# A change to a kernel

A Trainium2 kernel in Tile. Each change is traced through the code before it is run; then its result is given, and at the end why.

## The inputs

From the reference program:

~~~python
D_MODEL = 2048
BATCH = 1
SEQ = 128
DEPTH = 2
DEC_BATCH = 1
DEC_SEQ = 256
PAST_LEN = 128
GRID_W = 64
HEAD_DIM = 128
ROPE_QUARTER = HEAD_DIM // 4
ROPE_THETA = 10000.0
NORM_EPS = 1e-6
Q_BLOCK = 128
A_HEADS = 8
A_DK = 128
A_DV = 128
A_CHUNK = 32
A_W = A_HEADS * A_DV
B_HEADS = 8
B_KV_HEADS = 2
B_GROUP = B_HEADS // B_KV_HEADS
B_W = B_HEADS * HEAD_DIM
C_HEADS = 16
C_KV_HEADS = 4
C_GROUP = C_HEADS // C_KV_HEADS
C_W = C_HEADS * HEAD_DIM
WINDOW = 128
L0_SIZES = (A_HEADS * A_DK, A_HEADS * A_DK, A_HEADS * A_DK, A_W, A_W,
            B_W, B_KV_HEADS * HEAD_DIM, B_KV_HEADS * HEAD_DIM, B_W)
L0_IN = 3 * A_HEADS * A_DK + 2 * A_W + 2 * B_W + 2 * B_KV_HEADS * HEAD_DIM
L1_SIZES = (C_W, C_KV_HEADS * HEAD_DIM, C_KV_HEADS * HEAD_DIM, C_W)
L1_IN = 2 * C_W + 2 * C_KV_HEADS * HEAD_DIM
kernel_name = "hybrid_hgrn2_axialgqa_swa_prefix_dit_step"
_drawn_inputs = setup_inputs
def setup_inputs(seed: int = 0) -> dict:
    key = jax.random.key(seed)
    ks = jax.random.split(key, 32)
    D = D_MODEL
    def nrm(k, shape, s):
        return jax.random.normal(k, shape, jnp.float32) * s
    return {
        "x_prompt": nrm(ks[0], (BATCH, SEQ, D), 1.0),
        "x_sample": nrm(ks[1], (DEC_BATCH, DEC_SEQ, D), 1.0),
        "state_l0_hgrn": nrm(ks[2], (DEC_BATCH, 2, A_HEADS, A_DK, A_DV), 0.5),
        "cache_l0_k": nrm(ks[3], (DEC_BATCH, PAST_LEN, B_KV_HEADS, HEAD_DIM), 1.0),
        "cache_l0_v": nrm(ks[4], (DEC_BATCH, PAST_LEN, B_KV_HEADS, HEAD_DIM), 1.0),
        "cache_l1_k": nrm(ks[5], (DEC_BATCH, PAST_LEN, C_KV_HEADS, HEAD_DIM), 1.0),
        "cache_l1_v": nrm(ks[6], (DEC_BATCH, PAST_LEN, C_KV_HEADS, HEAD_DIM), 1.0),
        "c": nrm(ks[7], (DEC_BATCH, D), 1.0),
        "c_ctx": nrm(ks[8], (D,), 1.0),
        "lb_gamma": nrm(ks[9], (DEPTH + 1, 2, A_HEADS * A_DK), 0.1),
        "l0_norm": 1.0 + nrm(ks[10], (D,), 0.1),
        "l0_w_mod": nrm(ks[11], (D, 3 * D), D ** -0.5),
        "l0_b_mod": nrm(ks[12], (3 * D,), 0.02),
        "l0_w_in": nrm(ks[13], (D, L0_IN), D ** -0.5),
        "l0_w_out": nrm(ks[14], (A_W + B_W, D), (A_W + B_W) ** -0.5),
        "l0_a_onorm": 1.0 + nrm(ks[15], (A_DV,), 0.1),
        "l0_b_qnorm": 1.0 + nrm(ks[16], (HEAD_DIM,), 0.1),
        "l0_b_knorm": 1.0 + nrm(ks[17], (HEAD_DIM,), 0.1),
        "l1_norm": 1.0 + nrm(ks[18], (D,), 0.1),
        "l1_w_mod": nrm(ks[19], (D, 3 * D), D ** -0.5),
        "l1_b_mod": nrm(ks[20], (3 * D,), 0.02),
        "l1_w_in": nrm(ks[21], (D, L1_IN), D ** -0.5),
        "l1_w_out": nrm(ks[22], (C_W, D), C_W ** -0.5),
        "l1_c_qnorm": 1.0 + nrm(ks[23], (HEAD_DIM,), 0.1),
        "l1_c_knorm": 1.0 + nrm(ks[24], (HEAD_DIM,), 0.1),
        "l1_c_sink": nrm(ks[25], (C_HEADS,), 0.5),
    }
def setup_inputs(seed=0):
    import zlib
    import numpy as np
    out = dict(_drawn_inputs(seed))
    spreads = {}
    factors = {'state_l0_hgrn': 22.838,
     'cache_l0_k': 3.755,
     'cache_l0_v': 3.163,
     'l0_b_qnorm': 8.0,
     'l1_c_qnorm': 8.0,
     'l1_c_sink': 8.0}
    for name, (base, spread) in spreads.items():
        noise = np.random.default_rng([zlib.crc32(name.encode()), seed]).standard_normal(out[name].shape)
        drawn = base * np.exp(spread * noise) if base else spread * noise
        out[name] = jnp.asarray(drawn.astype(out[name].dtype))
    for name, factor in factors.items():
        out[name] = (out[name] * factor).astype(out[name].dtype)
    return out
~~~

## The kernel

This version passes the check below.

~~~python
from contextlib import ExitStack
import concourse.bass as bass
import concourse.tile as tile
from concourse import mybir
from concourse._compat import with_exitstack
F32 = mybir.dt.float32
F32R = mybir.dt.float32r
U8 = mybir.dt.uint8
AF = mybir.ActivationFunctionType
ALU = mybir.AluOpType
AX = mybir.AxisListType
P = 128
D = 2048
KT = D // P
T = 384
EPS = 1e-6
NEG = -1e30
BOOST = 100000
LATER = 0
RATE = 1.7
RATE1 = 0.7
RATE2 = 0.4
ON_PE = (0, 4, 1, 5)
START = ((0, 1), (1, 2), (2, 4), (4, 8), (8, 12), (12, 16))
C_ID, C_ONE, C_SCAN, C_SEL, C_ALL = 0, 128, 256, 640, 646
C_COS, C_SIN, C_ALL2 = 0, 256, 512
@with_exitstack
def trunk_kernel(ctx: ExitStack, tc: tile.TileContext, I, O):
    nc = tc.nc
    PSUM = bass.MemoryType.PSUM
    cpool = ctx.enter_context(tc.tile_pool(name="cpool", bufs=1))
    wpool = ctx.enter_context(tc.tile_pool(name="wpool", bufs=1))
    hpool = ctx.enter_context(tc.tile_pool(name="hpool", bufs=1))
    tpool = ctx.enter_context(tc.tile_pool(name="tpool", bufs=1))
    mpool = ctx.enter_context(tc.tile_pool(name="mpool", bufs=1))
    psm = ctx.enter_context(tc.tile_pool(name="psm", bufs=4, space=PSUM))
    psx = ctx.enter_context(tc.tile_pool(name="psx", bufs=4, space=PSUM))
    uid = [0]
    def nm(s):
        uid[0] += 1
        return f"{s}_{uid[0]}"
    def px():
        return psx.tile([P, 512], F32, tag="px", name=nm("px"))
    def t6(tag, dt=F32):
        return tpool.tile([P, 1536], dt, tag=f"t{tag}", name=nm(f"t{tag}"))
    def small(n, tag="sm", bufs=3):
        return mpool.tile([P, n], F32, tag=f"{tag}{n}", name=nm(tag), bufs=bufs)
    queue, due = [], []
    def later(n, f):
        while len(due) <= n:
            due.append([])
        due[n].append(f)
    def step():
        if due:
            for f in due.pop(0):
                f()
        while queue:
            try:
                next(queue[0])
                return
            except StopIteration:
                queue.pop(0)
    def drain():
        while queue or due:
            step()
    ct = cpool.tile([P, C_ALL], F32, name="ct")
    nc.sync.dma_start(ct, I["consts"])
    mk = cpool.tile([P, 4 * P], U8, name="mk")
    mkf = t6("K")[:, 0:4 * P]
    nc.scalar.dma_start(mkf, I["masks"])
    nc.vector.tensor_copy(mk, mkf)
    ident = ct[:, C_ID:C_ID + P]
    ones = ct[:, C_ONE:C_ONE + P]
    one1 = ct[:, C_ONE:C_ONE + 1]
    scanm = ct[:, C_SCAN:C_SCAN + T]
    sel, sel4 = ct[:, C_SEL:C_SEL + 2], ct[:, C_SEL + 2:C_SEL + 6]
    m_ge, m_le, m_gt, m_lt = (mk[:, i * P:(i + 1) * P] for i in range(4))
    nhalf = cpool.tile([P, 48], F32, name="nhalf")
    nc.vector.memset(nhalf, -0.5)
    def load_x(tag, g, eng):
        t = t6(tag).rearrange("p (b c) -> p b c", b=3)
        cs = slice(g * 512, (g + 1) * 512)
        eng.dma_start(t[:, 0, :], I["x_prompt"][0, :, cs])
        eng.dma_start(t[:, 1:3, :], I["x_sample"][0, :, cs].rearrange("(b p) c -> p b c", p=P))
        return t
    xs = [load_x("ABCD"[g], g, nc.sync) for g in range(4)]
    rowa = mpool.tile([P, P], F32, tag="p512", bufs=2, name="rowa")
    rowb = mpool.tile([P, P], F32, tag="p512", bufs=2, name="rowb")
    nc.scalar.dma_start(rowb[0:16, :], I["c_ctx"].rearrange("(k p) -> k p", p=P))
    nc.scalar.dma_start(rowb[16:32, :], I["c"][0].rearrange("(k p) -> k p", p=P))
    nc.scalar.dma_start(rowb[32:80, :], I["lb_gamma"].rearrange("i d (h p) -> (i d h) p", p=P))
    for l in range(2):
        nc.scalar.dma_start(rowa[64 * l:64 * l + 16, :], I[f"l{l}_norm"].rearrange("(k p) -> k p", p=P))
        nc.scalar.dma_start(rowa[64 * l + 16:64 * l + 64, :], I[f"l{l}_b_mod"].rearrange("(k p) -> k p", p=P))
    pt = px()
    nc.tensor.transpose(pt[:, 0:80], rowb[0:80, :], ident[0:80, 0:80])
    nc.tensor.transpose(pt[:, 128:256], rowa, ident)
    par = cpool.tile([P, 256], F32, name="par")
    nc.vector.tensor_copy(par[:, 0:80], pt[:, 0:80])
    nc.vector.tensor_copy(par[:, 128:256], pt[:, 128:256])
    gcol = [par[:, 128 + 64 * l:128 + 64 * l + 16] for l in range(2)]
    bcol = [par[:, 128 + 64 * l + 16:128 + 64 * l + 64] for l in range(2)]
    cs32 = cpool.tile([P, KT * 32], F32, name="cs32").rearrange("p (k c) -> p k c", k=KT)
    nc.vector.memset(cs32, 0.0)
    th = small(32)
    nc.scalar.activation(th, par[:, 0:32], AF.Tanh, scale=0.5)
    nc.vector.scalar_tensor_tensor(out=th, in0=th, scalar=1.0, in1=par[:, 0:32], op0=ALU.add, op1=ALU.mult)
    csil = cpool.tile([P, KT, 2], F32, name="csil")
    thv = th.rearrange("p (c k) -> p k c", c=2)
    nc.vector.tensor_scalar(out=csil, in0=thv, scalar1=0.5, scalar2=None, op0=ALU.mult)
    nc.vector.tensor_copy(cs32[:, :, 0:2], csil)
    lbg = par[:, 32:80].rearrange("p (i c) -> p i c", i=3)
    lbm = small(16)
    nc.vector.tensor_tensor(out=lbm, in0=lbg[:, 0], in1=lbg[:, 1], op=ALU.max)
    nc.vector.tensor_tensor(out=lbm, in0=lbm, in1=lbg[:, 2], op=ALU.max)
    lbe = mpool.tile([P, 3, 16], F32, tag="lbe", name="lbe")
    nc.vector.tensor_tensor(out=lbe, in0=lbg, in1=lbm.unsqueeze(1).broadcast_to([P, 3, 16]), op=ALU.subtract)
    nc.scalar.activation(lbe, lbe, AF.Exp)
    lbs = small(16)
    nc.vector.tensor_tensor(out=lbs, in0=lbe[:, 0], in1=lbe[:, 1], op=ALU.add)
    nc.vector.tensor_tensor(out=lbs, in0=lbs, in1=lbe[:, 2], op=ALU.add)
    lb = cpool.tile([P, 16], F32, name="lb")
    nc.vector.reciprocal(lbs, lbs)
    nc.vector.tensor_tensor(out=lb, in0=lbe[:, 0], in1=lbs, op=ALU.mult)
    onh = cpool.tile([P, P], F32, name="onh")
    nc.scalar.dma_start(onh, I["l0_a_onorm"].partition_broadcast(P))
    nc.vector.tensor_scalar(out=onh, in0=onh, scalar1=0.5, scalar2=None, op0=ALU.mult)
    nsink = cpool.tile([P, 16], F32, name="nsink")
    nc.scalar.dma_start(nsink, I["l1_c_sink"].partition_broadcast(P))
    sink = cpool.tile([P, 16], F32, name="sink")
    nc.vector.tensor_copy(sink, nsink)
    nc.vector.tensor_scalar(out=nsink, in0=nsink, scalar1=-1.0, scalar2=None, op0=ALU.mult)
    def swap(out, a, b):
        for i in range(2):
            nc.vector.tensor_tensor(out=out[..., i, :], in0=a[..., 1 - i, :], in1=b[..., i, :], op=ALU.mult)
    def quart(ap):
        return ap.rearrange("p (a two q) -> p a two q", two=2, q=32)
    def rope_tables(w, cosb, sinb):
        wb = apool.tile([P, P], F32, tag=f"wb_{w[-5:]}", name=nm("wb"))
        nc.gpsimd.dma_start(wb, I[w].partition_broadcast(P))
        cw = apool.tile([P, 2, P], F32, tag=f"cw_{w[-5:]}", name=nm("cw"))
        sw = apool.tile([P, 2, P], F32, tag=f"sw_{w[-5:]}", name=nm("sw"))
        for b in range(2):
            nc.vector.tensor_tensor(out=cw[:, b], in0=cosb[:, b], in1=wb, op=ALU.mult)
            swap(quart(sw[:, b]), quart(wb), quart(sinb[:, b]))
        return wb, cw, sw
    modc = [cpool.tile([P, 48, 2], F32, name=f"modc{l}") for l in range(2)]
    acol = [cpool.tile([P, KT, 2], F32, name=f"acol{l}") for l in range(2)]
    def w_view(w, k0, nk, c0, n=512):
        return w[k0 * P:(k0 + nk) * P, c0:c0 + n].rearrange("(k p) c -> p k c", p=P)
    def mod_cols(l, k0, nk, cp):
        like = (lambda a: a.rearrange("p (h b) c -> p h b c", h=2)) if len(cp.shape) == 4 else (lambda a: a)
        nc.vector.tensor_tensor(
            out=like(modc[l][:, k0:k0 + nk, :]), in0=cp,
            in1=like(bcol[l][:, k0:k0 + nk].unsqueeze(2).broadcast_to([P, nk, 2])), op=ALU.add)
        if KT <= k0 < 2 * KT:
            q = slice(k0 - KT, k0 - KT + nk)
            nc.vector.scalar_tensor_tensor(
                out=acol[l][:, q, :], in0=modc[l][:, k0:k0 + nk, :], scalar=1.0,
                in1=gcol[l][:, q].unsqueeze(2).broadcast_to([P, nk, 2]), op0=ALU.add, op1=ALU.mult)
    def mod_pe(l, k0, nk, tag, bufs, lag=False):
        n = nk * P
        k8 = 8 // nk
        ps = px()
        raws = []
        def products(i):
            for j in range(k8):
                kt = k8 * i + j
                nc.tensor.matmul(ps[32 * (j % 4):32 * (j % 4) + 32, 0:n], lhsT=cs32[:, kt, :], rhs=raws[i][:, j],
                                 start=(kt < 4), stop=(kt >= KT - 4))
        for i in range(2 * nk):
            raw = wpool.tile([P, k8, n], F32, tag=tag, bufs=bufs, name=nm("mraw"))
            nc.sync.dma_start(raw, w_view(I[f"l{l}_w_mod"], k8 * i, k8, k0 * P, n))
            raws.append(raw)
            if not lag:
                products(i)
            elif i:
                products(i - 1)
            if i < 2 * nk - 1:
                yield
        if lag:
            yield 0
            products(2 * nk - 1)
        ev = mpool.tile([P, 512], F32, tag="t2", bufs=3, name=nm("ev"))
        nc.scalar.copy(ev[:, 0:n], ps[:, 0:n])
        if lag:
            yield 0
        cp = px()
        for b in range(nk):
            nc.tensor.matmul(cp[:, 2 * b:2 * b + 2], lhsT=ev[:, b * P:b * P + P], rhs=sel, start=True, stop=True)
        mod_cols(l, k0, nk, cp[:, 0:2 * nk].rearrange("p (k c) -> p k c", c=2))
        yield
    def mod_acc(l, grp):
        w = I[f"l{l}_w_mod"]
        acc = mpool.tile([P, 2, 512], F32, tag="acc", name=nm("acc"))
        for k2 in range(8):
            raw = wpool.tile([P, 2, 512], F32, tag="mraw", bufs=2, name=nm("mraw"))
            nc.sync.dma_start(raw, w_view(w, 2 * k2, 2, grp * 512))
            for j in range(2):
                for c in range(2):
                    s = csil[:, 2 * k2 + j, c:c + 1]
                    if k2 == 0 and j == 0:
                        nc.vector.tensor_scalar(out=acc[:, c], in0=raw[:, j], scalar1=s, scalar2=None, op0=ALU.mult)
                    else:
                        nc.vector.scalar_tensor_tensor(out=acc[:, c], in0=raw[:, j], scalar=s, in1=acc[:, c],
                                                       op0=ALU.mult, op1=ALU.add)
            yield 0 if k2 == 7 else None
        return acc
    def mod_dve(l, grp):
        acc = yield from mod_acc(l, grp)
        ps = px()
        for j in range(4):
            nc.tensor.matmul(ps[32 * j:32 * j + 32, 0:256], lhsT=ones[:, 0:32],
                             rhs=acc[:, j % 2, 256 * (j // 2):256 * (j // 2) + 256], start=True, stop=True)
        ev = mpool.tile([P, 512], F32, tag="t2", bufs=3, name=nm("ev"))
        nc.scalar.copy(ev[:, 0:256], ps[:, 0:256])
        yield 0
        cp = px()
        for b in range(2):
            nc.tensor.matmul(cp[:, 4 * b:4 * b + 4], lhsT=ev[:, b * P:b * P + P], rhs=sel4, start=True, stop=True)
        mod_cols(l, 4 * grp, 4, cp[:, 0:8].rearrange("p (b h c) -> p h b c", b=2, h=2))
        yield
    gates = {}
    def mod_gate(l, g, tag):
        acc = yield from mod_acc(l, 8 + g)
        bb = mpool.tile([P, 512], F32, tag="t2", bufs=3, name=nm("bb"))
        c0 = 2 * D + 512 * g
        nc.gpsimd.dma_start(bb, I[f"l{l}_b_mod"][c0:c0 + 512].partition_broadcast(P))
        gb = t6(tag)[:, 0:1024].rearrange("p (c n) -> p c n", c=2)
        for c in range(2):
            ps = px()
            nc.tensor.matmul(ps, lhsT=ones, rhs=acc[:, c], start=True, stop=True)
            nc.vector.tensor_tensor(out=gb[:, c], in0=ps, in1=bb, op=ALU.add)
        gates[l, g] = gb
        yield
    def mod_any(l, grp):
        if grp in ON_PE:
            yield from mod_pe(l, 4 * grp, 2, "mraw", 2, True)
            yield from mod_pe(l, 4 * grp + 2, 2, "mraw", 2, True)
        else:
            yield from mod_dve(l, grp)
    background = []
    pump_state = [0.0, 0.0]
    def unit():
        while background:
            try:
                next(background[0])
                return
            except StopIteration:
                background.pop(0)
    def pump():
        pump_state[0] += pump_state[1]
        while pump_state[0] >= 1.0:
            unit()
            pump_state[0] -= 1.0
    def finish(key):
        while key not in gates and background:
            unit()
    def w_pieces(w, c0, q):
        for k2 in range(2):
            kt = 4 * q + 2 * k2
            with tc.high_priority(BOOST):
                raw = wpool.tile([P, 2, 512], F32, tag="raw", bufs=5, name=nm("raw"))
                nc.sync.dma_start(raw, w_view(w, kt, 2, c0))
                hi = wpool.tile([P, 2, 512], F32R, tag="whi", bufs=2, name=nm("whi"))
                nc.scalar.copy(hi, raw)
                lo = wpool.tile([P, 2, 512], F32R, tag="wlo", bufs=2, name=nm("wlo"))
                nc.vector.tensor_tensor(out=lo, in0=raw, in1=hi.bitcast(F32), op=ALU.subtract)
            yield kt, hi, lo
    def group(w, c0, hq, fm, after=None):
        nt = 4 if fm else 3
        ps = [psm.tile([P, 512], F32, tag="mm", name=nm("mm")) for _ in range(nt)]
        for q in range(4):
            hh, hl = hq[q]
            for kt, hi, lo in w_pieces(w, c0, q):
                for c in range(nt):
                    cs = slice(c * P, c * P + P)
                    for k in range(2):
                        kq = kt + k - 4 * q
                        if fm:
                            ops = ((hi[:, k, cs], hh[:, kq]), (hi[:, k, cs], hl[:, kq]), (lo[:, k, cs], hh[:, kq]))
                        else:
                            ops = ((hh[:, kq, cs], hi[:, k]), (hh[:, kq, cs], lo[:, k]), (hl[:, kq, cs], hi[:, k]))
                        for i, (a, b) in enumerate(ops):
                            nc.tensor.matmul(ps[c][:, 0:T] if fm else ps[c], lhsT=a, rhs=b,
                                             start=(kt + k == 0 and i == 0), stop=(kt + k == KT - 1 and i == 2))
                step()
                pump()
            if after is not None:
                after(q)
        return ps
    def group_a(w, c0, hq, after=None):
        return group(w, c0, hq, True, after)
    def group_b(w, c0, hq, after=None):
        return group(w, c0, hq, False, after)
    def hq_tiles(q):
        return [hpool.tile([P, 4, T], F32R, tag=f"h{s}{q}", name=nm(f"h{s}{q}")) for s in ("h", "l")]
    def sum_sq(ss, x, g):
        for b in range(3):
            junk = mpool.tile([P, 512], F32, tag="t2", bufs=3, name=nm("junk"))
            nc.scalar.activation(junk, x[:, b, :], AF.Square, accum_out=ss[:, b, g:g + 1])
    def turn_x(x, xt, copy):
        for k in range(4):
            ps = px()
            for b in range(3):
                nc.tensor.transpose(ps[:, b * P:b * P + P], x[:, b, k * P:k * P + P], ident)
            copy(xt[:, k, :], ps[:, 0:T])
    def rpow(out, ss, n, eps):
        nc.vector.tensor_scalar(out=out, in0=ss, scalar1=1.0 / n, scalar2=eps, op0=ALU.mult, op1=ALU.add)
        nc.gpsimd.tensor_tensor(out=out, in0=out, in1=nhalf[:, 0:out.shape[1]], op=ALU.pow)
    def rstd_row(ss):
        r = small(3)
        nc.vector.tensor_reduce(out=r, in_=ss, axis=AX.X, op=ALU.add)
        rpow(r, r, D, EPS)
        dg = mpool.tile([P, 3, P], F32, tag="t2", bufs=3, name=nm("dg"))
        for b in range(3):
            nc.vector.tensor_scalar(out=dg[:, b], in0=ident, scalar1=r[:, b:b + 1], scalar2=None, op0=ALU.mult)
        ps = px()
        nc.tensor.matmul(ps[:, 0:T], lhsT=ones, rhs=dg.rearrange("p b t -> p (b t)"), start=True, stop=True)
        rb = mpool.tile([P, T], F32, tag="rb", name=nm("rb"))
        nc.scalar.copy(rb, ps[:, 0:T])
        return rb
    CT = ((0, slice(0, P)), (1, slice(P, T)))
    def modulate(l, q, xt, rb, hq=None, ks=range(4)):
        hh, hl = hq_tiles(q) if hq is None else hq
        for k in ks:
            kt = 4 * q + k
            t = mpool.tile([P, T], F32, tag="ht", bufs=2, name=nm("ht"))
            for c, s in CT:
                a, b = acol[l][:, kt, c:c + 1], modc[l][:, kt, c:c + 1]
                nc.vector.scalar_tensor_tensor(out=t[:, s], in0=xt[:, k, s], scalar=a, in1=rb[:, s],
                                               op0=ALU.mult, op1=ALU.mult)
                nc.scalar.activation(hh[:, k, s], t[:, s], AF.Identity, bias=b)
                nc.vector.scalar_tensor_tensor(out=hl[:, k, s], in0=t[:, s], scalar=b,
                                               in1=hh[:, k, s].bitcast(F32), op0=ALU.add, op1=ALU.subtract)
        return hh, hl
    def split(dst, k, src):
        nc.scalar.copy(dst[0][:, k], src)
        nc.vector.tensor_tensor(out=dst[1][:, k], in0=src, in1=dst[0][:, k].bitcast(F32), op=ALU.subtract)
    RS = 1.0 / P
    def k_prep(l, kv, kh, vv, tabs, pool, ck, cv):
        wb, cw, sw = tabs
        n = kh * P
        ss = small(3 * kh)
        for b in range(3):
            for h in range(kh):
                junk = mpool.tile([P, 512], F32, tag="t2", bufs=3, name=nm("junk"))
                nc.scalar.activation(junk[:, 0:P], kv[:, b, h * P:h * P + P], AF.Square,
                                     accum_out=ss[:, b * kh + h:b * kh + h + 1])
        rpow(ss, ss, P, EPS)
        kc = pool.tile([P, 768], F32, tag="p", bufs=2, name=nm("ck"))
        nc.gpsimd.dma_start(kc[:, 0:n], ck[0].rearrange("s h d -> s (h d)"))
        for b in range(3):
            k3 = kv[:, b, 0:n].rearrange("p (h d) -> p h d", d=P)
            rb = ss[:, b * kh:(b + 1) * kh].unsqueeze(2).broadcast_to([P, kh, P])
            if b == 0:
                nc.vector.tensor_tensor(out=k3, in0=k3, in1=rb, op=ALU.mult)
                nc.vector.tensor_tensor(out=k3, in0=k3, in1=wb.unsqueeze(1).broadcast_to([P, kh, P]), op=ALU.mult)
            else:
                rope(kv[:, b, 0:n], kh, cw[:, b - 1], sw[:, b - 1])
                nc.vector.tensor_tensor(out=k3, in0=k3, in1=rb, op=ALU.mult)
        nc.gpsimd.dma_start(O[f"k{l}"][0].rearrange("s h d -> s (h d)"), kv[:, 0, 0:n])
        nc.gpsimd.dma_start(O[f"v{l}"][0].rearrange("s h d -> s (h d)"), vv[:, 0, :])
        kT = pool.tile([P, 4, 512], F32, tag="kT", name=nm("kT"))
        for h in range(kh):
            ps = px()
            for i, src in enumerate((kv[:, 1, :], kv[:, 2, :], kc, kv[:, 0, :])):
                nc.tensor.transpose(ps[:, i * P:i * P + P], src[:, h * P:h * P + P], ident)
            nc.scalar.copy(kT[:, h], ps)
        vc = pool.tile([P, 512], F32, tag="cv", name=nm("cv"))
        nc.gpsimd.dma_start(vc[:, 0:n], cv[0].rearrange("s h d -> s (h d)"))
        vs = [vv[:, 1, :], vv[:, 2, :], vc, vv[:, 0, :]]
        return kT, vs
    def rope(x, nh, cw, sw):
        x3 = x.rearrange("p (h d) -> p h d", d=P)
        t2 = mpool.tile([P, 512], F32, tag="t2", bufs=3, name=nm("t2"))
        xv = x.rearrange("p (h a two q) -> p h a two q", h=nh, two=2, q=32)
        tv = t2[:, 0:nh * P].rearrange("p (h a two q) -> p h a two q", h=nh, two=2, q=32)
        sv = sw.rearrange("p (a two q) -> p a two q", two=2, q=32).unsqueeze(1).broadcast_to([P, nh, 2, 2, 32])
        for i in range(2):
            nc.vector.tensor_tensor(out=tv[:, :, :, i, :], in0=xv[:, :, :, 1 - i, :], in1=sv[:, :, :, i, :], op=ALU.mult)
        nc.vector.tensor_tensor(out=x3, in0=x3, in1=cw.unsqueeze(1).broadcast_to([P, nh, P]), op=ALU.mult)
        nc.vector.tensor_tensor(out=x, in0=x, in1=t2[:, 0:nh * P], op=ALU.add)
    def q_prep(qr, tabs, tag):
        wb, cw, sw = tabs
        rs = small(12, "rs", 4)
        for b in range(3):
            for h in range(4):
                junk = mpool.tile([P, 512], F32, tag="t2", bufs=3, name=nm("junk"))
                nc.scalar.activation(junk[:, 0:P], qr[:, b, h * P:h * P + P], AF.Square,
                                     accum_out=rs[:, 4 * b + h:4 * b + h + 1])
        rpow(rs, rs, 1.0, P * EPS)
        nrs = small(12, "nrs", 4)
        nc.vector.tensor_scalar(out=nrs, in0=rs, scalar1=-1.0, scalar2=None, op0=ALU.mult)
        q3 = qr[:, 0, :].rearrange("p (h d) -> p h d", d=P)
        nc.vector.tensor_tensor(out=q3, in0=q3, in1=wb.unsqueeze(1).broadcast_to([P, 4, P]), op=ALU.mult)
        for b in (1, 2):
            rope(qr[:, b, :], 4, cw[:, b - 1], sw[:, b - 1])
        qT = t6(tag).rearrange("p (b c) -> p b c", b=3)
        for b in range(3):
            ps = px()
            for h in range(4):
                nc.tensor.transpose(ps[:, h * P:h * P + P], qr[:, b, h * P:h * P + P], ident)
            nc.scalar.copy(qT[:, b], ps)
        return qT, rs, nrs
    def attend(l, g, units, qT, rs, nrs, kT, vs, oT, pool, pttags):
        def scores(b, hs, ptt):
            n = P if b == 0 else T
            nh = len(hs)
            i = 4 * b + hs[0]
            p = pool.tile([P, 768], F32, tag="p", bufs=2, name=nm("p"))[:, 0:nh * n].rearrange("p (h k) -> p h k", h=nh)
            mx, nb, sm = (small(nh, t, 4) for t in ("mx", "nb", "sum"))
            ss = []
            if b == 0:
                s = px()
                for j, h in enumerate(hs):
                    nc.tensor.matmul(s[:, j * P:j * P + P], lhsT=qT[:, b, h * P:h * P + P],
                                     rhs=kT[:, g, 3 * P:4 * P], start=True, stop=True)
                    ss.append(s[:, j * P:j * P + P])
                nc.vector.tensor_reduce(out=mx, in_=s.rearrange("p (h k) -> p h k", h=4), axis=AX.X, op=ALU.max)
            else:
                for j, h in enumerate(hs):
                    s = px()
                    nc.tensor.matmul(s[:, 0:n], lhsT=qT[:, b, h * P:h * P + P], rhs=kT[:, g, 0:n], start=True, stop=True)
                    if l == 1:
                        nc.vector.copy_predicated(s[:, P:2 * P] if b == 1 else s[:, 0:P], m_gt if b == 1 else m_lt, neg)
                    nc.vector.tensor_reduce(out=mx[:, j:j + 1], in_=s[:, 0:n], axis=AX.X, op=ALU.max)
                    ss.append(s[:, 0:n])
            nc.vector.tensor_tensor(out=nb, in0=mx, in1=nrs[:, i:i + nh], op=ALU.mult)
            if l == 1:
                sk = slice(4 * g + hs[0], 4 * g + hs[0] + nh)
                nc.vector.tensor_tensor(out=nb, in0=nb, in1=nsink[:, sk], op=ALU.min)
            for j in range(nh):
                nc.scalar.activation(p[:, j], ss[j], AF.Exp, bias=nb[:, j:j + 1], scale=rs[:, i + j:i + j + 1],
                                     accum_out=sm[:, j:j + 1])
            if l == 1:
                nc.vector.tensor_tensor(out=nb, in0=nb, in1=sink[:, sk], op=ALU.add)
                nc.scalar.activation(nb, nb, AF.Exp)
                nc.vector.tensor_tensor(out=sm, in0=sm, in1=nb, op=ALU.add)
            nc.vector.tensor_scalar(out=sm, in0=sm, scalar1=2.0, scalar2=None, op0=ALU.mult)
            nc.vector.reciprocal(sm, sm)
            for j in range(nh):
                nc.scalar.activation(p[:, j], p[:, j], AF.Copy, scale=sm[:, j:j + 1])
            later(0, lambda: turn(b, hs, p, ptt))
            if hs[-1] == 3:
                later(1, lambda: values(b, ptt))
        def turn(b, hs, p, ptt):
            if b == 0:
                pp = px()
                for j in range(4):
                    nc.tensor.transpose(pp[:, j * P:j * P + P], p[:, j], ident)
                nc.scalar.copy(ptt[:, 0], pp)
                return
            for j, h in enumerate(hs):
                pp = px()
                for k in range(3):
                    nc.tensor.transpose(pp[:, k * P:k * P + P], p[:, j, k * P:k * P + P], ident)
                nc.scalar.copy(ptt[:, :, h * P:h * P + P], pp[:, 0:T].rearrange("p (k c) -> p k c", c=P))
        def values(b, ptt):
            ks = (3,) if b == 0 else (0, 1, 2)
            o = px()
            for j, kb in enumerate(ks):
                nc.tensor.matmul(o, lhsT=vs[kb][:, g * P:g * P + P], rhs=ptt[:, j], start=(j == 0), stop=(j == len(ks) - 1))
            nc.scalar.copy(oT[:, :, b * P:b * P + P], o.rearrange("p (h t) -> p h t", h=4))
        for b in units:
            ptt = t6(pttags[b % 2]).rearrange("p (k c) -> p k c", k=3)
            for hs in ((0, 1, 2, 3),) if b == 0 else ((0, 1), (2, 3)):
                scores(b, hs, ptt)
                yield
    def gate_fm(ps, out):
      with tc.high_priority(BOOST):
        nc.scalar.activation(out, ps, AF.Tanh, scale=0.5)
        nc.vector.scalar_tensor_tensor(out=out, in0=out, scalar=1.0, in1=ps, op0=ALU.add, op1=ALU.mult)
    ss0 = mpool.tile([P, 3, 4], F32, tag="ssx", name="ss0")
    xT = []
    for g in range(4):
        x = xs[g]
        sum_sq(ss0, x, g)
        xt = t6("EFGH"[g]).rearrange("p (k t) -> p k t", k=4)
        turn_x(x, xt, nc.vector.tensor_copy)
        xT.append(xt)
    rb0 = rstd_row(ss0)
    W0 = I["l0_w_in"]
    vt = [None, None]
    def fm_tile(tag):
        return t6(tag).rearrange("p (h t) -> p h t", t=T)
    def tm_tile(tag):
        return t6(tag).rearrange("p (b c) -> p b c", b=3)
    h0 = [hq_tiles(q) for q in range(4)]
    lf = [[fm_tile("AB"[g]) for g in range(2)], [fm_tile("CD"[g]) for g in range(2)]]
    qs = [fm_tile("KL"[g]) for g in range(2)]
    first = [(lf[0][0], 1024), (lf[1][0], 2048), (lf[0][1], 1536), (lf[1][1], 2560), (qs[0], 0), (qs[1], 512)]
    def start_group(acc, c0, k0, k1, copy):
        ps = [psm.tile([P, 512], F32, tag="mm", name=nm("mm")) for _ in range(4)]
        for kt in range(k0, k1, 2):
            n = min(2, k1 - kt)
            raw = wpool.tile([P, n, 512], F32, tag="mraw", bufs=2, name=nm("raw"))
            nc.sync.dma_start(raw, w_view(W0, kt, n, c0))
            hi = wpool.tile([P, n, 512], F32R, tag="whi", bufs=2, name=nm("whi"))
            nc.scalar.copy(hi, raw)
            lo = wpool.tile([P, n, 512], F32R, tag="wlo", bufs=2, name=nm("wlo"))
            nc.vector.tensor_tensor(out=lo, in0=raw, in1=hi.bitcast(F32), op=ALU.subtract)
            hh, hl = h0[kt // 4]
            for c in range(4):
                for k in range(n):
                    kq = kt % 4 + k
                    wh, wl = hi[:, k, c * P:c * P + P], lo[:, k, c * P:c * P + P]
                    nc.tensor.matmul(ps[c][:, 0:T], lhsT=wh, rhs=hh[:, kq], start=(kt + k == k0), stop=False)
                    nc.tensor.matmul(ps[c][:, 0:T], lhsT=wh, rhs=hl[:, kq], start=False, stop=False)
                    nc.tensor.matmul(ps[c][:, 0:T], lhsT=wl, rhs=hh[:, kq], start=False, stop=(kt + k == k1 - 1))
            yield
        for c in range(4):
            if copy:
                nc.scalar.copy(acc[:, c], ps[c][:, 0:T])
            else:
                nc.vector.tensor_tensor(out=acc[:, c], in0=acc[:, c], in1=ps[c][:, 0:T], op=ALU.add)
    def start_mod(k0, k1):
        for k in range(k0, k1, 2):
            n = min(2, k1 - k)
            yield from mod_pe(0, k, n, "raw", 5)
            yield from mod_pe(0, KT + k, n, "raw", 5)
            modulate(0, k // 4, xT[k // 4], rb0, h0[k // 4], range(k % 4, k % 4 + n))
    def start_products(k0, k1):
        for acc, c0 in first:
            yield from start_group(acc, c0, k0, k1, k0 == 0)
    phases = START
    for _ in start_mod(*phases[0]):
        pass
    for i, (k0, k1) in enumerate(phases):
        nxt, n_nxt = iter(()), 0
        if i + 1 < len(phases):
            k2, k3 = phases[i + 1]
            nxt, n_nxt = start_mod(k2, k3), 4 * (k3 - k2)
        n = len(first) * ((k1 - k0 + 1) // 2)
        done = 0
        for j, _ in enumerate(start_products(k0, k1)):
            while done < (j + 1) * n_nxt // n:
                next(nxt, None)
                done += 1
        for _ in nxt:
            pass
    for g in range(2):
        for d in range(2):
            e = lf[d][g]
            nc.vector.tensor_scalar(out=e, in0=e, scalar1=-1.0, scalar2=44.0, op0=ALU.mult, op1=ALU.min)
            nc.scalar.activation(e, e, AF.Exp)
    for g in range(2):
        th = fm_tile("EF"[g])
        nc.scalar.activation(th, qs[g], AF.Tanh, scale=0.5)
        nc.vector.scalar_tensor_tensor(out=qs[g], in0=th, scalar=1.0, in1=qs[g], op0=ALU.add, op1=ALU.mult)
    def evict_tm(ps, t):
        with tc.high_priority(BOOST):
            for b in range(3):
                nc.scalar.copy(t[:, b], ps[b])
    hg_ctx = ctx.enter_context(ExitStack())
    gpool = hg_ctx.enter_context(tc.tile_pool(name="hgpool", bufs=1))
    attz = [gpool.tile([P, 3, P], F32, name=f"attz{d}") for d in range(2)]
    for d in range(2):
        nc.vector.memset(attz[d], 0.0)
    sso = cpool.tile([P, 2, 3, 4], F32, name="sso")
    def log_f(g):
        for d in range(2):
            e = lf[d][g]
            l1 = fm_tile("E")
            for h in range(4):
                hd = d * 8 + 4 * g + h
                nc.scalar.activation(l1[:, h], e[:, h], AF.Ln, bias=one1, scale=lb[:, hd:hd + 1])
            nc.scalar.activation(e, e, AF.Ln, bias=one1)
            nc.vector.tensor_tensor(out=e, in0=l1, in1=e, op=ALU.subtract)
    def hgrn_heads(g):
        log_f(g)
        yield
        for h in range(4):
            hd = 4 * g + h
            s0 = gpool.tile([P, 2, P], F32, tag="s0", bufs=2, name=nm("s0"))
            nc.gpsimd.dma_start(s0, I["state_l0_hgrn"][0, :, hd].rearrange("s k v -> k s v"))
            dirs = []
            for d in range(2):
                dirs.append(hgrn_decay(g, h, d))
                yield
            hold = {}
            later(0, lambda g=g, h=h, dirs=dirs, hold=hold: hgrn_att(g, h, dirs, hold))
            later(1, lambda g=g, h=h, dirs=dirs, hold=hold, s0=s0: hgrn_state(g, h, dirs, hold, s0))
            later(2, lambda g=g, h=h, dirs=dirs, hold=hold, s0=s0: hgrn_out(g, h, dirs, hold, s0))
            yield
    def hgrn_decay(g, h, d):
        fs, sc = (0, 1) if d == 0 else (1, 0)
        hg = gpool.tile([P, 3, T], F32, tag="hg", bufs=2, name=nm("hg"))
        C, Kf, Em = (hg[:, i] for i in range(3))
        x = lf[d][g][:, h]
        if d == 0:
            nc.vector.tensor_tensor_scan(out=C, data0=scanm, data1=x, initial=0.0, op0=ALU.mult, op1=ALU.add)
        else:
            nc.vector.tensor_tensor_scan(out=C[:, ::-1], data0=scanm, data1=x[:, ::-1], initial=0.0,
                                         op0=ALU.mult, op1=ALU.add)
        nc.scalar.activation(Kf, x, AF.Exp)
        nc.scalar.activation(Kf, Kf, AF.Identity, bias=one1, scale=-1.0)
        C6 = C.rearrange("p (s t) -> p s t", t=64)
        ea = C6[:, :, 31:32] if d == 0 else C6[:, :, 32:33]
        nc.vector.tensor_tensor(out=x.rearrange("p (s t) -> p s t", t=64), in0=C6, in1=ea.broadcast_to([P, 6, 64]),
                                op=ALU.subtract)
        dd = small(18, "dd", 4).rearrange("p (s i) -> p s i", i=3)
        nc.scalar.activation(dd[:, :, 0:2], C6[:, :, 31::32] if d == 0 else C6[:, :, 0:33:32], AF.Exp)
        nc.scalar.activation(Em, x, AF.Exp, scale=-1.0)
        nc.scalar.activation(x, x, AF.Exp)
        x6 = x.rearrange("p (s t) -> p s t", t=64)
        nc.vector.tensor_copy(dd[:, :, 2:3], x6[:, :, 63:64] if d == 0 else x6[:, :, 0:1])
        dA, d64, dB = (dd[:, :, i:i + 1] for i in ((0, 1, 2) if d == 0 else (1, 0, 2)))
        Qr, Kr = C, Em
        nc.vector.scalar_tensor_tensor(out=Qr, in0=x, scalar=0.5, in1=qs[g][:, h], op0=ALU.mult, op1=ALU.mult)
        nc.vector.tensor_tensor(out=Kr, in0=Em, in1=Kf, op=ALU.mult)
        v4 = lambda a: a.rearrange("p (b s t) -> p b s t", s=2, t=64)
        b6 = lambda a, i: a.rearrange("p (b s) i -> p b s i", s=2)[:, :, i, :]
        Qx = x[:, 0:192].rearrange("p (b t) -> p b t", t=64)
        Kx = x[:, 192:384].rearrange("p (b t) -> p b t", t=64)
        Q128 = gpool.tile([P, 2, P], F32, tag="q128", bufs=3, name=nm("q128"))
        Q4 = Q128.rearrange("p b (s t) -> p b s t", s=2)
        K4 = Kf[:, 0:2 * P].rearrange("p (b s) -> p b s", b=2)
        K5 = K4.rearrange("p b (s t) -> p b s t", s=2)
        def mulb(out, a, f, n):
            nc.vector.tensor_tensor(out=out, in0=a, in1=f.broadcast_to([P, n, 64]), op=ALU.mult)
        kb = slice(0, 2) if d == 0 else slice(0, 3, 2)
        mulb(Qx, v4(Qr)[:, :, sc], b6(dA, sc), 3)
        mulb(Kx, v4(Kr)[:, :, fs], b6(dB, fs), 3)
        mulb(K5[:, :, sc], v4(Kr)[:, kb, sc], b6(dB, sc)[:, kb], 2)
        mulb(K5[:, :, fs], Kx[:, kb], b6(d64, sc)[:, kb], 2)
        mulb(Q4[:, :, fs], v4(Qr)[:, 1:3, fs], b6(dA, fs)[:, 1:3], 2)
        mulb(Q4[:, :, sc], Qx[:, 1:3], b6(d64, fs)[:, 1:3], 2)
        dt = small(1, "dt", 6)
        nc.vector.tensor_tensor(out=dt, in0=d64[:, 2 * (1 + d)], in1=d64[:, 2 * (1 + d) + 1], op=ALU.mult)
        return Qr, Kr, Qx, Kx, K4, Q128, dt
    def hgrn_att(g, h, dirs, hold):
        kt_ps = px()
        for d in range(2):
            fs, sc = (0, 1) if d == 0 else (1, 0)
            Qr, Kr, Qx, Kx, K4, Q128, dt = dirs[d]
            m1 = px()
            for b in range(3):
                bs = slice(b * P, b * P + P)
                nc.tensor.matmul(m1[:, bs], lhsT=Kr[:, bs], rhs=Qr[:, bs], start=True, stop=True)
            for b in range(3):
                o0 = b * P + 64 * sc
                nc.tensor.matmul(m1[64 * fs:64 * fs + 64, o0:o0 + 64], lhsT=Kx[:, b], rhs=Qx[:, b], start=True, stop=True)
            nc.vector.copy_predicated(attz[d], (m_ge, m_le)[d].unsqueeze(1).broadcast_to([P, 3, P]),
                                      m1[:, 0:T].rearrange("p (b t) -> p b t", b=3))
            for i in range(2):
                nc.tensor.transpose(kt_ps[:, (2 * d + i) * P:(2 * d + i) * P + P], K4[:, i], ident)
        hold["att"] = att = gpool.tile([P, 3, P], F32, tag="att", name=nm("att"))
        nc.vector.tensor_tensor(out=att, in0=attz[0], in1=attz[1], op=ALU.add)
        hold["k4t"] = k4t = gpool.tile([P, 4, P], F32, tag="k4t", name=nm("k4t"))
        nc.scalar.copy(k4t.rearrange("p i s -> p (i s)"), kt_ps)
    def hgrn_state(g, h, dirs, hold, s0):
        hc = slice(h * P, h * P + P)
        u = px()
        for i, b in enumerate((0, 1, 0, 2)):
            nc.tensor.matmul(u[:, i * P:i * P + P], lhsT=hold["k4t"][:, i], rhs=vt[g][:, b, hc], start=True, stop=True)
        uv = u.rearrange("p (d i v) -> p d i v", d=2, i=2)
        so = gpool.tile([P, 2, P], F32, tag="so", name=nm("so"))
        nc.scalar.copy(so, uv[:, :, 0])
        nc.gpsimd.dma_start(O["state"][0, :, 4 * g + h].rearrange("s k v -> k s v"), so)
        hold["s1"] = s1 = gpool.tile([P, 2, P], F32, tag="s1", name=nm("s1"))
        for d in range(2):
            nc.vector.scalar_tensor_tensor(out=s1[:, d], in0=s0[:, d], scalar=dirs[d][6], in1=uv[:, d, 1],
                                           op0=ALU.mult, op1=ALU.add)
    def hgrn_out(g, h, dirs, hold, s0):
        hc = slice(h * P, h * P + P)
        att, s1 = hold["att"], hold["s1"]
        o = px()
        for b in range(3):
            bs = slice(b * P, b * P + P)
            nc.tensor.matmul(o[:, bs], lhsT=att[:, b], rhs=vt[g][:, b, hc], start=True, stop=(b == 0))
            if b:
                f = b - 1
                nc.tensor.matmul(o[:, bs], lhsT=dirs[f][5][:, f], rhs=s0[:, f], start=False, stop=False)
                nc.tensor.matmul(o[:, bs], lhsT=dirs[1 - f][5][:, f], rhs=s1[:, 1 - f], start=False, stop=True)
        for b in range(3):
            junk = mpool.tile([P, 512], F32, tag="t2", bufs=3, name=nm("junk"))
            nc.scalar.activation(junk[:, 0:P], o[:, b * P:b * P + P], AF.Square, accum_out=sso[:, g, b, h:h + 1])
        nc.scalar.copy(vt[g][:, :, hc], o[:, 0:T].rearrange("p (b v) -> p b v", b=3))
    background += [mod_any(1, 4 * p + g) for g in range(4) for p in range(2)] + [mod_gate(0, g, "KL"[g]) for g in range(2)]
    pump_state[1] = RATE
    for g in range(2):
        vt[g] = tm_tile("GH"[g])
        evict_tm(group_b(W0, 3072 + 512 * g, h0), vt[g])
        queue.append(hgrn_heads(g))
    qr = []
    for g in range(2):
        qr.append(tm_tile("FM"[g]))
        evict_tm(group_b(W0, 5120 + 512 * g, h0), qr[g])
    kv0 = tm_tile("E")
    evict_tm(group_b(W0, 6144, h0), kv0)
    drain()
    hg_ctx.close()
    apool = ctx.enter_context(tc.tile_pool(name="apool", bufs=1))
    neg = apool.tile([P, P], F32, name="neg")
    nc.vector.memset(neg, NEG)
    def tables(l, q, k, tag):
        ct2 = t6(tag)[:, 0:512]
        nc.gpsimd.dma_start(ct2, I["consts2"])
        cosb = ct2[:, 0:256].rearrange("p (b d) -> p b d", b=2)
        sinb = ct2[:, 256:512].rearrange("p (b d) -> p b d", b=2)
        return rope_tables(q, cosb, sinb), rope_tables(k, cosb, sinb)
    oA, oB = [vt[0], vt[1]], [fm_tile("AB"[g]) for g in range(2)]
    def attention0():
        tabq, tabk = tables(0, "l0_b_qnorm", "l0_b_knorm", "K")
        yield
        kT, vs = k_prep(0, kv0, 2, kv0[:, :, 256:512], tabk, apool, I["cache_l0_k"], I["cache_l0_v"])
        yield
        for g in range(2):
            qT, rs, nrs = q_prep(qr[g], tabq, "KL"[g])
            yield
            yield from attend(0, g, (0, 1, 2), qT, rs, nrs, kT, vs, oB[g], apool, "CD")
    queue.append(attention0())
    o0 = [None] * 4
    def norm_oA(g):
        r = small(12)
        rpow(r, sso[:, g].rearrange("p b h -> p (b h)"), P, EPS)
        o4 = oA[g].rearrange("p b (h v) -> p (b h) v", h=4)
        nc.vector.tensor_tensor(out=o4, in0=o4, in1=r.unsqueeze(2).broadcast_to([P, 12, P]), op=ALU.mult)
    for g in range(2):
        norm_oA(g)
        ps = group_b(W0, 4096 + 512 * g, h0)
        G = tm_tile("FM"[g])
        for b in range(3):
            gate_fm(ps[b], G[:, b])
        for b in range(3):
            g4 = G[:, b].rearrange("p (h v) -> p h v", h=4)
            nc.vector.tensor_tensor(out=g4, in0=g4, in1=onh.unsqueeze(1).broadcast_to([P, 4, P]), op=ALU.mult)
        nc.vector.tensor_tensor(out=oA[g], in0=oA[g], in1=G, op=ALU.mult)
    def turn_oA(g):
        o0[g] = hq_tiles(g)
        for h in range(4):
            ps = px()
            for b in range(3):
                nc.tensor.transpose(ps[:, b * P:b * P + P], oA[g][:, b, h * P:h * P + P], ident)
            split(o0[g], h, ps[:, 0:T])
    def split_all(dst, src):
        for h in range(4):
            split(dst, h, src[:, h])
    def gate_heads(ps, o):
        gs = []
        for h in range(4):
            G = mpool.tile([P, T], F32, tag="ht", bufs=2, name=nm("gt"))
            gate_fm(ps[h][:, 0:T], G)
            nc.vector.tensor_tensor(out=o[:, h], in0=o[:, h], in1=G, op=ALU.mult)
    def after0(q):
        if q < 2:
            turn_oA(q)
        if q == 2:
            o0[2] = hq_tiles(2)
            split_all(o0[2], oB[0])
    gate_heads(group_a(W0, 6656, h0), oB[0])
    drain()
    gate_heads(group_a(W0, 7168, h0, after0), oB[1])
    o0[3] = hq_tiles(3)
    split_all(o0[3], oB[1])
    y1d = tc.dram_tile([T, D], F32, name="y1d")
    background += [mod_gate(0, g, "KL"[g % 2]) for g in range(2, 4)]
    pump_state[1] = RATE1
    ss1 = mpool.tile([P, 3, 4], F32, tag="ssx", name="ss1")
    yT = [fm_tile("EFGH"[g]) for g in range(4)]
    for g in range(4):
        x = load_x("CD"[g % 2], g, nc.gpsimd)
        ps = group_b(I["l0_w_out"], 512 * g, o0)
        finish((0, g))
        gb = gates[0, g]
        y = tm_tile("AB"[g % 2])
        for b in range(3):
            with tc.high_priority(BOOST):
                nc.vector.tensor_tensor(out=y[:, b], in0=ps[b], in1=gb[:, min(b, 1)], op=ALU.mult)
                nc.vector.tensor_tensor(out=y[:, b], in0=y[:, b], in1=x[:, b], op=ALU.add)
        nc.gpsimd.dma_start(y1d[:, 512 * g:512 * g + 512].rearrange("(b p) c -> p b c", p=P), y)
        sum_sq(ss1, y, g)
        if g < 3:
            later(0, lambda y=y, g=g: turn_x(y, yT[g], nc.scalar.copy))
        else:
            turn_x(y, yT[g], nc.vector.tensor_copy)
    rb1 = rstd_row(ss1)
    h1 = [modulate(1, q, yT[q], rb1) for q in range(4)]
    W1 = I["l1_w_in"]
    background += [mod_gate(1, g, "ABCK"[g]) for g in range(4)]
    pump_state[1] = RATE2
    tabq, tabk = tables(1, "l1_c_qnorm", "l1_c_knorm", "K")
    k1 = tm_tile("A")
    evict_tm(group_b(W1, 2048, h1), k1)
    v1 = tm_tile("M")
    evict_tm(group_b(W1, 2560, h1), v1)
    oC = [fm_tile("EFGH"[g]) for g in range(4)]
    kv1 = {}
    def prep1():
        kv1["k"], kv1["v"] = k_prep(1, k1, 4, v1, tabk, apool, I["cache_l1_k"], I["cache_l1_v"])
        yield
    def attention1(g, qr):
        qT, rs, nrs = q_prep(qr, tabq, "D")
        yield
        yield from attend(1, g, (0, 1, 2), qT, rs, nrs, kv1["k"], kv1["v"], oC[g], apool, "KL")
    queue.append(prep1())
    for g in range(4):
        qr = tm_tile("BC"[g % 2])
        evict_tm(group_b(W1, 512 * g, h1), qr)
        queue.append(attention1(g, qr))
    o1 = [None] * 4
    def after1(q):
        if q < 3:
            o1[q] = hq_tiles(q)
            split_all(o1[q], oC[q])
    for g in range(4):
        if g == 3:
            drain()
        gate_heads(group_a(W1, 3072 + 512 * g, h1, after1 if g == 3 else None), oC[g])
    o1[3] = hq_tiles(3)
    split_all(o1[3], oC[3])
    for g in range(4):
        y = tm_tile("DL"[g % 2])
        nc.gpsimd.dma_start(y, y1d[:, 512 * g:512 * g + 512].rearrange("(b p) c -> p b c", p=P))
        ps = group_b(I["l1_w_out"], 512 * g, o1)
        finish((1, g))
        gb = gates[1, g]
        for b in range(3):
            t = mpool.tile([P, 512], F32, tag="t2", bufs=3, name=nm("t2"))
            nc.vector.tensor_tensor(out=t, in0=ps[b], in1=gb[:, min(b, 1)], op=ALU.mult)
            nc.vector.tensor_tensor(out=y[:, b], in0=y[:, b], in1=t, op=ALU.add)
            cs = slice(512 * g, 512 * g + 512)
            dst = O["y_prompt"][0, :, cs] if b == 0 else O["y_sample"][0, (b - 1) * P:b * P, cs]
            nc.sync.dma_start(dst, y[:, b])
_INS = ['x_prompt', 'x_sample', 'state_l0_hgrn', 'cache_l0_k', 'cache_l0_v', 'cache_l1_k', 'cache_l1_v', 'c', 'c_ctx',
        'lb_gamma', 'l0_norm', 'l0_w_mod', 'l0_b_mod', 'l0_w_in', 'l0_w_out', 'l0_a_onorm', 'l0_b_qnorm', 'l0_b_knorm',
        'l1_norm', 'l1_w_mod', 'l1_b_mod', 'l1_w_in', 'l1_w_out', 'l1_c_qnorm', 'l1_c_knorm', 'l1_c_sink']
_OUTS = [("y_prompt", (1, 128, 2048)), ("y_sample", (1, 256, 2048)), ("state", (1, 2, 8, 128, 128)),
         ("k0", (1, 128, 2, 128)), ("v0", (1, 128, 2, 128)), ("k1", (1, 128, 4, 128)), ("v1", (1, 128, 4, 128))]
def _constants():
    import numpy as np
    t = np.zeros((P, C_ALL), np.float32)
    t[:, C_ID:C_ID + P] = np.eye(P)
    t[:, C_ONE:C_ONE + P] = 1.0
    t2 = np.zeros((P, C_ALL2), np.float32)
    t[:, C_SCAN:C_SCAN + T] = (np.arange(T) % 64 != 0).astype(np.float32)
    for c in range(2):
        t[c::32, C_SEL + c][:4] = 1.0
    for j in range(4):
        t[32 * j, C_SEL + 2 + j] = 1.0
    inv = (np.float32(10000.0) ** (-np.arange(32, dtype=np.float32) / np.float32(32))).astype(np.float32)
    pos = np.arange(256)
    ar = (pos // 64).astype(np.float32)[:, None] * inv
    ac = (pos % 64).astype(np.float32)[:, None] * inv
    ang = np.concatenate([ar, ar, ac, ac], axis=-1)
    sgn = np.where((np.arange(P) // 32) % 2 == 0, -1.0, 1.0).astype(np.float32)
    t2[:, C_COS:C_COS + 256] = np.cos(ang).reshape(2, P, P).transpose(1, 0, 2).reshape(P, 256)
    t2[:, C_SIN:C_SIN + 256] = (np.sin(ang) * sgn).reshape(2, P, P).transpose(1, 0, 2).reshape(P, 256)
    r, c = np.arange(P)[:, None], np.arange(P)[None, :]
    m = np.concatenate([c >= r, c <= r, c > r, c < r], axis=1).astype(np.float32)
    return t, t2, m
def _program(shapes):
    import concourse.bacc as _bacc
    nc = _bacc.Bacc("TRN2", target_bir_lowering=False, num_devices=1)
    I = {n: nc.dram_tensor(f"in_{n}_dram", s, d, kind="ExternalInput").ap() for n, (s, d) in shapes.items()}
    O = {n: nc.dram_tensor(f"out_{i}_dram", s, F32, kind="ExternalOutput").ap() for i, (n, s) in enumerate(_OUTS)}
    with tile.TileContext(nc) as tc:
        trunk_kernel(tc, I, O)
    return nc
def kernel(**inputs):
    import numpy as _np
    from concourse.bass_utils import run_bass_kernel_spmd as _run
    consts, consts2, masks = _constants()
    arrays = {f"in_{n}_dram": _np.ascontiguousarray(inputs[n]) for n in _INS}
    arrays["in_consts_dram"], arrays["in_consts2_dram"], arrays["in_masks_dram"] = consts, consts2, masks
    shapes = {n[3:-5]: (a.shape, mybir.dt.from_np(a.dtype)) for n, a in arrays.items()}
    r = _run(_program(shapes), [arrays], core_ids=[0])
    return tuple(r.results[0][f"out_{i}_dram"] for i in range(len(_OUTS)))
~~~

## The check

Each version is built for the chip and then run in the instruction-level simulator with its race detector on. The run must end, and the outputs must be finite and agree with the reference within bounds. A version can fail by a data race, a semaphore race, a deadlock, NaN or inf, wrong values, a read of memory that it has not written, or a refusal by the build. The simulator fills memory that was never written with NaN and refuses most reads of bytes that still belong to an earlier tile. Tile gives a tile its slot at its first write; tiles of one tag take their slots in the order in which the code first writes them, while other ready work may be reordered; a deadlock over slots is found when the kernel is built.

## Change 1, to the kernel above

~~~diff
--- before.py
+++ after.py
@@ -17,10 +17,11 @@
 NEG = -1e30
 BOOST = 100000
 LATER = 0
-RATE = 1.7
+RATE = 0.9
+RATE0 = 0.8
 RATE1 = 0.7
 RATE2 = 0.4
-ON_PE = (0, 4, 1, 5)
+ON_PE = ()
 START = ((0, 1), (1, 2), (2, 4), (4, 8), (8, 12), (12, 16))
 C_ID, C_ONE, C_SCAN, C_SEL, C_ALL = 0, 128, 256, 640, 646
 C_COS, C_SIN, C_ALL2 = 0, 256, 512
@@ -494,7 +495,7 @@
         ps = [psm.tile([P, 512], F32, tag="mm", name=nm("mm")) for _ in range(4)]
         for kt in range(k0, k1, 2):
             n = min(2, k1 - kt)
-            raw = wpool.tile([P, n, 512], F32, tag="mraw", bufs=2, name=nm("raw"))
+            raw = wpool.tile([P, n, 512], F32, tag="raw", bufs=5, name=nm("raw"))
             nc.sync.dma_start(raw, w_view(W0, kt, n, c0))
             hi = wpool.tile([P, n, 512], F32R, tag="whi", bufs=2, name=nm("whi"))
             nc.scalar.copy(hi, raw)
@@ -524,6 +525,8 @@
         for acc, c0 in first:
             yield from start_group(acc, c0, k0, k1, k0 == 0)
     phases = START
+    background += [mod_any(1, 4 * p + g) for g in range(4) for p in range(2)]
+    pump_state[1] = RATE0
     for _ in start_mod(*phases[0]):
         pass
     for i, (k0, k1) in enumerate(phases):
@@ -537,6 +540,7 @@
             while done < (j + 1) * n_nxt // n:
                 next(nxt, None)
                 done += 1
+            pump()
         for _ in nxt:
             pass
     for g in range(2):
@@ -677,7 +681,7 @@
             junk = mpool.tile([P, 512], F32, tag="t2", bufs=3, name=nm("junk"))
             nc.scalar.activation(junk[:, 0:P], o[:, b * P:b * P + P], AF.Square, accum_out=sso[:, g, b, h:h + 1])
         nc.scalar.copy(vt[g][:, :, hc], o[:, 0:T].rearrange("p (b v) -> p b v", b=3))
-    background += [mod_any(1, 4 * p + g) for g in range(4) for p in range(2)] + [mod_gate(0, g, "KL"[g]) for g in range(2)]
+    background += [mod_gate(0, g, "KL"[g]) for g in range(2)]
     pump_state[1] = RATE
     for g in range(2):
         vt[g] = tm_tile("GH"[g])
~~~

### Trace

1. The hunks in order.
 - Constants: `RATE` 1.7 to 0.9, new `RATE0 = 0.8`, `ON_PE = ()`.
 - `start_group`: `raw` moves from tag "mraw" (2 slots) to "raw" (5 slots).
 - The eight layer-1 `mod_any` generators enter `background` before the start phases, at `RATE0`.
 - `pump()` is added per product trip.
 - The later `background +=` keeps only the two `mod_gate(0, g, "KL"[g])`.

2. Slot sizes. `start_group` writes [P, n, 512] with n ≤ 2, at most 4096 bytes. The other "raw" users are `w_pieces` with [P,2,512] and `mod_pe` with `k8 * n` = 1024 floats. All say `bufs=5`. "mraw" keeps `bufs=2` through `mod_acc`, so no space grows.

3. Does every group suit `mod_dve`? With `ON_PE = ()`, `grp in ON_PE` is false for 0 to 7. For grp 4, `mod_cols(1, 16, 4, ...)` meets `KT <= k0`, so `q` is 0:4 of `acol[1]`. `sel4` column j picks row 32j, which holds `acc[:, j % 2, 256 * (j // 2)...]`. Column j = 2h + c and block b land on k = 2h + b, as the `like` view says. The four matmuls write separate 32-partition quadrants with full K; each `start=True` clears only its quadrant's written-bits, as the Trainium skill's PSUM page states. Values are right.

4. Are early reads covered? The first unit runs after `start_mod(0,1)`, and the units read `csil`, `ones`, `sel4`, `bcol[1]` and `gcol[1]`, all written in the prologue. `background` and `mod_any` are defined above the new line. Outside `mod_cols`, `modc[1]` and `acol[1]` are first read in `modulate(1, ...)`.

5. Could start-phase slots form a cycle? `start_mod` may hold one px bank (`ps` in `mod_pe`) across a pump. `mod_dve` finishes with its `ps` before `yield 0` and takes `cp` afterwards, inside four slots. Across that yield it holds one `ev` of three "t2" slots; the interleaved `mod_pe(..., "raw", 5)` writes and reads its own `ev` without a yield between. `acc` is single, but generators run one at a time. "mm" is untouched by modulation.

6. Could mixed "raw" users block? A `start_group` raw is freed by `hi` and `lo`; these wait on "whi"/"wlo" freed by matmuls reading `h0` pieces modulated in the previous phase. A `mod_pe` raw is freed by `products(i)` at once, as `lag` is false. Every release is emitted before the tile that needs the slot.

7. The sharper question: does a gate tile take "K" or "L" before attention's `qT`? A gate lives until the `l0_w_out` products, which need attention, so that order would be a cycle. Start trips: 6 groups × (1+1+1+2+2+2) = 54, so 43.2 credits and 43 units. `mod_dve` takes 8 + 1 + 1 = 10 units, so the modulations end at unit 80. Gate 0 writes `gb` at unit 89, gate 1 at unit 98.

8. Group trips t add 0.9 each. Unit 89: 45.8/0.9, trip 51. Unit 98: 54.8/0.9, trip 61. `attention0` is queued after five groups, at trip 40. Trip 41 makes the tables (tag K), 42 `k_prep`, 43 `q_prep` 0 (K), 44 to 48 five score units, 49 `q_prep` 1 (L). So K goes table, `qT`, gate (51), and L goes `qT` (49), gate (61). The fear closes with `yield from attend(0, g, ...)` emitted in time.

9. Are the modulations done in time? After 72 trips the credit is 43.2 + 64.8 = 108 against 98 needed. `finish((0, g))` would run any remainder in list order anyway.

10. The changed fraction moves later gates. It is about 0 entering `RATE1` (0.4 before). Gate (0,2) writes K near trip 13, after gate (0,0) was read at trip 8; gate (0,3) writes L at 26, after 16. Rounding by one trip changes nothing.

11. Entering `RATE2` the fraction is about 0.4. Gate (1,0), tag A: trip 22, after `prep1` read `k1` at 17. Gate (1,1), tag B: trip 44 or 45; `qr` for g = 2 is evicted at 40 and read by `q_prep` at 41. Gate (1,2), tag C: near 67, after `q_prep` 3 at 49. Gate (1,3), tag K: trip 90, after the `drain()` at 72.

12. New engine neighbours. The `mod_acc` DVE operations take SBUF inputs starting at partition 0, as do the `start_group` ones, so no quadrant mismatch arises. DMA into reused "mraw" is ordered by Tile's semaphores.

13. Forecast: no fault was found. The riskiest new access is the gate write into "K" and "L" beside attention; the trip counts 43 < 51 and 49 < 61, with `gb = t6(tag)` coming after `qT = t6(tag)`, close it. The version should pass.

Verdict before the run: it passes the check (chance of passing: 91 in 100).

### Result

The version passed the check.

## Why change 1 passed

A near version deadlocked:

~~~text
DeadlockException: Deadlock detected!
Tile tF_1056_5588 (needed by I-5589, InstActivation from kernel.py::473) is waiting for a slot of tag 'tF' of pool 'tpool' (bufs=1); all of that tag's slots are held by tF_675_3671.
Tile whi_1097_5752 (needed by I-5753, InstTensorCopy from kernel.py::267) is waiting for a slot of tag 'whi' of pool 'wpool' (bufs=2); all of that tag's slots are held by whi_1062_5608, whi_1087_5701.
Tile mm_1059_5604 (needed by I-5618, InstMatmult from kernel.py::286) is waiting for a slot of tag 'mm' of pool 'psm' (bufs=4); all of that tag's slots are held by mm_1058_5603, mm_943_5119, mm_944_5120, mm_945_5121.
[cut]
~~~

From that version to this one:

~~~diff
--- before.py
+++ after.py
@@ -18,9 +18,9 @@
 BOOST = 100000
 LATER = 0
-RATE = 1.7
-RATE0 = 0.7
+RATE = 0.9
+RATE0 = 0.8
 RATE1 = 0.7
 RATE2 = 0.4
-ON_PE = (0, 4, 1, 5)
+ON_PE = ()
 START = ((0, 1), (1, 2), (2, 4), (4, 8), (8, 12), (12, 16))
 C_ID, C_ONE, C_SCAN, C_SEL, C_ALL = 0, 128, 256, 640, 646
~~~

The version could most easily have broken at the single slot of tag "K". `gb = t6(tag)` in `mod_gate` keeps it until the `l0_w_out` products, and `tables` and `q_prep` in `attention0` need it before that. Emission order decides, through `RATE = 0.9`. The start phases spend 43 units (54 trips at 0.8), and gate (0,0) writes `gb` at unit 89, group trip 51. The table takes "K" at trip 41 and `qT` at 43. "L" goes to `qT` at 49 and to the gate at 61.

The near version has `ON_PE = (0, 4, 1, 5)`, so modulation takes 88 units and the gate writes at unit 97. Its start phases give 37.8, and at `RATE = 1.7` the remaining 59.2 is reached at trip 35, six trips before the table. The table then waits for a gate that is read only after attention. `q_prep` never frees `qr[0]`, likely the holder `tF_675_3671`. `G = tm_tile("FM"[g])` then waits for "tF", and the "mm" and "whi" waits pile up behind it. The "K" wait itself is not in the uncut message.

The rule comes from the stated slot behaviour: tiles of one tag are first written in code order, and a cycle over slots is found at build.

On a chip. No chip run of this version is shown, and a pass in the simulator leaves that open.

The trace in hindsight. The forecast was right. Steps 7 and 8 decided it: they name the cycle and count 43 against 51 and 49 against 61, and both pairs recount. The 54 start trips, unit 80, and units 89 and 98 also hold. The later counts in steps 9 to 11 (108 credits; trips 13, 26, 22, 44, 67, 90) hold to within one trip. The pass settles the doubts over "raw", px and the later gate tags for the checker.

To carry over. When background work paced by a rate is started earlier or re-paced, count the trip at which each long-lived tile is first written in a single-slot tag, and compare it with every foreground use of that tag that must finish before the tile's reader.
